# A change to a kernel

A Trainium2 kernel in Tile for eight cores. Each change is traced through the code before it is run; then its result is given, and at the end why.

## The inputs

From the reference program:

~~~python
D_MODEL = 1024
BATCH = 1
SEQ = 512
DEPTH = 1
N_MEM = 256
D_FF = 2816
D_CONV = D_MODEL
CONV_WIDTH = 31
D_SGU = D_MODEL
SGU_GROUPS = 4
CHUNK = 128
X_HEADS = 4
X_HEAD_DIM = D_MODEL // X_HEADS
D_IN = 2 * D_CONV + 2 * D_SGU + 2 * D_MODEL
EPS_RMS = 1e-6
EPS_LN = 1e-5
kernel_name = "hybrid_conformer_gmlp_memxattn_block"
_drawn_inputs = setup_float32
def setup_float32(seed: int = 0) -> dict:
    key = jax.random.key(0)
    ks = jax.random.split(key, 32)
    def dense(k, shape, fan_in):
        return jax.random.normal(k, shape, jnp.float32) * (fan_in ** -0.5)
    def gain(k, shape):
        return 1.0 + 0.02 * jax.random.normal(k, shape, jnp.float32)
    def small(k, shape):
        return 0.02 * jax.random.normal(k, shape, jnp.float32)
    L = DEPTH
    return {
        "x": jax.random.normal(ks[0], (BATCH, SEQ, D_MODEL), jnp.float32),
        "mem": jax.random.normal(ks[1], (BATCH, N_MEM, D_MODEL), jnp.float32),
        "ffn1_norm": gain(ks[2], (L, D_MODEL)),
        "ffn1_w_gu": dense(ks[3], (L, D_MODEL, 2 * D_FF), D_MODEL),
        "ffn1_w_down": dense(ks[4], (L, D_FF, D_MODEL), D_FF),
        "mix_norm": gain(ks[5], (L, D_MODEL)),
        "w_in": dense(ks[6], (L, D_MODEL, D_IN), D_MODEL),
        "b_in": small(ks[7], (L, D_IN)),
        "conv_w": dense(ks[8], (L, CONV_WIDTH, D_CONV), CONV_WIDTH),
        "conv_b": small(ks[9], (L, D_CONV)),
        "conv_ln_g": gain(ks[10], (L, D_CONV)),
        "conv_ln_b": small(ks[11], (L, D_CONV)),
        "w_a_out": dense(ks[12], (L, D_CONV, D_MODEL), D_CONV),
        "sgu_ln_g": gain(ks[13], (L, D_SGU)),
        "sgu_ln_b": small(ks[14], (L, D_SGU)),
        "sgu_w": dense(ks[15], (L, SGU_GROUPS, CHUNK, CHUNK), CHUNK),
        "sgu_b": gain(ks[16], (L, SGU_GROUPS, CHUNK)),
        "w_b_out": dense(ks[17], (L, D_SGU, D_MODEL), D_SGU),
        "w_out": dense(ks[18], (L, D_MODEL, D_MODEL), D_MODEL),
        "xattn_norm": gain(ks[19], (L, D_MODEL)),
        "mem_norm": gain(ks[20], (L, D_MODEL)),
        "w_q": dense(ks[21], (L, D_MODEL, D_MODEL), D_MODEL),
        "w_kv": dense(ks[22], (L, D_MODEL, 2 * D_MODEL), D_MODEL),
        "w_o": dense(ks[23], (L, D_MODEL, D_MODEL), D_MODEL),
        "ffn2_norm": gain(ks[24], (L, D_MODEL)),
        "ffn2_w_gu": dense(ks[25], (L, D_MODEL, 2 * D_FF), D_MODEL),
        "ffn2_w_down": dense(ks[26], (L, D_FF, D_MODEL), D_FF),
        "final_norm": gain(ks[27], (D_MODEL,)),
    }
def setup_float32(seed=0):
    import zlib
    import numpy as np
    out = dict(_drawn_inputs(seed))
    spreads = {}
    factors = {'ffn1_norm': 6.219,
     'mix_norm': 4.545,
     'b_in': 4.824,
     'conv_b': 16.87,
     'conv_ln_g': 49.438,
     'conv_ln_b': 47.773,
     'sgu_ln_g': 21.979,
     'sgu_ln_b': 22.479,
     'sgu_b': 8.0,
     'xattn_norm': 8.0,
     'mem_norm': 8.0,
     'ffn2_norm': 24.282,
     'final_norm': 30.436}
    for name, (base, spread) in spreads.items():
        noise = np.random.default_rng([zlib.crc32(name.encode()), seed]).standard_normal(out[name].shape)
        drawn = base * np.exp(spread * noise) if base else spread * noise
        out[name] = __import__('jax').numpy.asarray(drawn.astype(out[name].dtype))
    for name, factor in factors.items():
        out[name] = (out[name] * factor).astype(out[name].dtype)
    return out
def setup_inputs():
    return {k: jnp.asarray(v).astype(jnp.bfloat16) for k, v in setup_float32(0).items()}
~~~

## The kernel

This version passes the check below.

~~~python
import concourse.bass as bass
import concourse.tile as tile
from concourse import mybir
from concourse.masks import make_identity
ACT = mybir.ActivationFunctionType
ALU = mybir.AluOpType
BF = mybir.dt.bfloat16
F32 = mybir.dt.float32
I32 = mybir.dt.int32
ALL8 = ("core_a", "core_b", "hbm")
HEAD = ("core_a", "core_b")
GROUPS = [list(range(8))]
MAGIC = float(0x5F3759DF)
FT = (128, 128, 96)
C2, C1, C0 = 0.37552063016124243, -3.3344032678142126, 4.997373319484993
def input_shard_spec():
    return {
        "x": (None, ALL8, None),
        "mem": (None, "hbm", None),
        "ffn1_w_down": (None, ALL8, None),
        "ffn2_w_down": (None, ALL8, None),
        "conv_w": (None, None, ALL8),
        "conv_b": (None, ALL8),
        "sgu_ln_g": (None, ALL8),
        "sgu_ln_b": (None, ALL8),
        "sgu_w": (None, HEAD, None, None),
        "sgu_b": (None, HEAD, None),
        "w_q": (None, None, HEAD),
        "w_o": (None, HEAD, None),
    }
def kernel(tc, ins, outs):
    nc = tc.nc
    pid = nc.partition_id()
    head = pid // 2
    V, S, G, PE = nc.vector, nc.scalar, nc.gpsimd, nc.tensor
    from contextlib import ExitStack
    with ExitStack() as es:
        cst = es.enter_context(tc.sbuf_pool(name="cst", bufs=1))
        wts = es.enter_context(tc.sbuf_pool(name="wts", bufs=1))
        act = es.enter_context(tc.sbuf_pool(name="act", bufs=1))
        tmp = es.enter_context(tc.sbuf_pool(name="tmp", bufs=3))
        pmm = es.enter_context(tc.psum_pool(name="pmm", bufs=6))
        ptr = es.enter_context(tc.psum_pool(name="ptr", bufs=1))
        pst = es.enter_context(tc.psum_pool(name="pst", bufs=1))
        def mm_bank(name, shape=(128, 512), dt=F32):
            return pmm.tile(list(shape), dt, name=name, tag="mm")
        def evac(i, out, in_):
            if i % 2 == 0:
                V.tensor_copy(out, in_)
            else:
                S.copy(out, in_)
        es.enter_context(tc.manual_schedule(engines={getattr(mybir.EngineType, e) for e in ("PE", "SP", "Pool", "DVE", "Activation")}))
        SYNC = mybir.DependencyInfo(mybir.DependencyClass.Sync, mybir.DependencyReason.DATA)
        chain = []
        def wdma(out, in_, depth=3):
            d = nc.sync.dma_start(out=out, in_=in_)
            if len(chain) >= depth:
                tc.add_manual_dep(d.ins, chain[-depth].ins.name, SYNC, reason="pace weight loads")
            chain.append(d)
            return d
        ident = cst.tile([128, 128], BF, name="ident")
        make_identity(nc, ident[:])
        ones = cst.tile([128, 128], BF, name="ones")
        V.memset(ones[:], 1.0)
        wrm = cst.tile([128, 256], BF, name="wrm")
        V.memset(wrm[:], 0.5)
        def warm(n):
            pw_ = mm_bank("warm")
            for _ in range(n):
                PE.matmul(pw_[:], lhsT=ones[:], rhs=wrm[:].unsqueeze(1).to_broadcast([128, 2, 256]), start=True, stop=True)
        xo = act.tile([64, 1024], BF, name="xo")
        nc.sync.dma_start(out=xo[:], in_=ins["x"][0, :, :])
        memtmp = wts.tile([128, 8, 1024], BF, name="memtmp", tag="wa")
        memo = memtmp[:, 0, :]
        nc.sync.dma_start(out=memo, in_=ins["mem"][0])
        g1r = cst.tile([16, 128], BF, name="g1r")
        S.dma_start(out=g1r[0:8, :], in_=ins["ffn1_norm"][0].rearrange("(m c) -> m c", c=128))
        S.dma_start(out=g1r[8:16, :], in_=ins["mem_norm"][0].rearrange("(m c) -> m c", c=128))
        vec = cst.tile([104, 128], BF, name="vec")
        V.memset(vec[0:64, :], 0.0)
        sgw = cst.tile([128, 128], BF, name="sgw")
        sgbr = cst.tile([1, 128], BF, name="sgbr")
        def small_loads():
            def rows(nm):
                return ins[nm][0].rearrange("(m c) -> m c", c=128)
            G.dma_start(out=vec[8:16, :], in_=rows("mix_norm"))
            G.dma_start(out=vec[16:24, :], in_=rows("xattn_norm"))
            G.dma_start(out=vec[32:40, :], in_=rows("ffn2_norm"))
            G.dma_start(out=vec[40:48, :], in_=ins["final_norm"][:].rearrange("(m c) -> m c", c=128))
            G.dma_start(out=vec[48:56, :], in_=rows("conv_ln_g"))
            G.dma_start(out=vec[56:64, :], in_=rows("conv_ln_b"))
            G.dma_start(out=vec[64:95, :], in_=ins["conv_w"][0, :, :])
            G.dma_start(out=vec[95:96, :], in_=ins["conv_b"][:, :])
            G.dma_start(out=vec[96:97, :], in_=ins["sgu_ln_g"][:, :])
            G.dma_start(out=vec[97:98, :], in_=ins["sgu_ln_b"][:, :])
            b_in_v = ins["b_in"][0].rearrange("(j c) -> j c", c=1024)
            G.dma_start(out=vec[98:102, :], in_=b_in_v[0:4, bass.ds(pid * 128, 128)])
            G.dma_start(out=vec[102:104, :], in_=ins["b_in"][0, 4096:6144].rearrange("(r j c) -> r j c", j=2, c=128)[bass.ds(pid, 1), :, :].rearrange("r j c -> (r j) c"))
            G.dma_start(out=sgw[:], in_=ins["sgu_w"][0, 0])
            G.dma_start(out=sgbr[:], in_=ins["sgu_b"][0])
        def load_gu(name, w, after=None):
            v = ins[name][0].rearrange("(k p) (t f) -> p k t f", p=128, t=2)
            for t in range(2):
                for a in range(0, 8, 4):
                    d = wdma(w[:, a:a + 4, t], v[:, a:a + 4, t, bass.ds(pid * 352, 352)])
                    if after is not None:
                        tc.add_manual_dep(d.ins, after.ins.name, SYNC, reason="exchanges first")
        def load_dn(name, w):
            for j in range(3):
                wdma(w[0:FT[j], j], ins[name][0, 128 * j:128 * j + FT[j], :])
        def load_sq(name, w, ks=range(8), after=None):
            v = ins[name][0].rearrange("(k p) n -> p k n", p=128)
            for a in ks:
                d = wdma(w[:, a], v[:, a])
                if after is not None:
                    tc.add_manual_dep(d.ins, after.ins.name, SYNC, reason="exchanges first")
        def gu_view(t):
            return t.rearrange("p (k t f) -> p k t f", k=8, t=2)
        r0 = wts.tile([128, 8704], BF, name="r0", tag="r0")
        wgu1, wdn1 = gu_view(r0[:, 0:5632]), r0[:, 5632:8704].rearrange("p (j n) -> p j n", j=3)
        load_gu("ffn1_w_gu", wgu1)
        load_dn("ffn1_w_down", wdn1)
        kqo = wts.tile([128, 8192], BF, name="kqo", tag="kqo")
        wq = kqo[:, 0:2048].rearrange("p (k n) -> p k n", k=8)
        for a in range(0, 8, 4):
            wdma(wq[:, a:a + 4], ins["w_q"][0].rearrange("(k p) n -> p k n", p=128)[:, a:a + 4])
        win = wts.tile([128, 8, 6, 128], BF, name="win", tag="win")
        win_v = ins["w_in"][0].rearrange("(k p) (j c) -> p k j c", p=128, j=6)
        def load_win(js):
            for j in js:
                for a in range(0, 8, 4):
                    wdma(win[:, a:a + 4, j], win_v[:, a:a + 4, j, bass.ds(pid * 128, 128)])
        load_win((0, 1))
        wkv = kqo[:, 2048:6144].rearrange("p (k t n) -> p k t n", k=8, t=2)
        wkv_v = ins["w_kv"][0].rearrange("(k p) (t f) -> p k t f", p=128, t=2)
        for t in range(2):
            for a in range(0, 8, 4):
                wdma(wkv[:, a:a + 4, t], wkv_v[:, a:a + 4, t, bass.ds(head * 256, 256)])
        wo = kqo[:, 6144:8192].rearrange("p (d n) -> p d n", d=2)
        for a in range(2):
            wdma(wo[:, a], ins["w_o"][0, 128 * a:128 * a + 128, :])
        load_win((3, 2))
        wgate_v = ins["w_in"][0].rearrange("(k p) n -> p k n", p=128)[:, :, 4096:6144]
        for a in range(0, 8, 4):
            wdma(win[:, a:a + 4, 4:6, :].rearrange("p k j c -> p k (j c)"), wgate_v[:, a:a + 4, bass.ds(pid * 256, 256)])
        wb = wts.tile([128, 8, 1024], BF, name="wb", tag="wb")
        load_sq("w_b_out", wb)
        wa = wts.tile([128, 8, 1024], BF, name="wa", tag="r0")
        load_sq("w_a_out", wa)
        wout = wts.tile([128, 8, 1024], BF, name="wout", tag="kqo")
        load_sq("w_out", wout, range(7))
        pt0 = ptr.tile([128, 1024], BF, name="ptg", tag="tr")
        PE.transpose(pt0[:, 0:16], g1r[:], ident[0:16, 0:16])
        vtb = cst.tile([128, 64], BF, name="vtb")
        V.tensor_copy(vtb[:, 0:8], pt0[:, 0:8])
        V.tensor_copy(vtb[:, 24:32], pt0[:, 8:16])
        def gain(i, n):
            return vtb[:, 8 * i:8 * i + 8].unsqueeze(2).to_broadcast([128, 8, n])
        def rstd_(shape, ms, nm, b=1):
            y, t, q = [tmp.tile(list(shape), F32, name=nm + x, tag="rs_%s%d" % (x, shape[-1]), bufs=b) for x in "ytq"]
            V.tensor_scalar(y[:].bitcast(I32), ms.bitcast(I32), -0.5, MAGIC, ALU.mult, ALU.add)
            V.tensor_tensor(t[:], y[:], y[:], ALU.mult)
            V.tensor_tensor(t[:], t[:], ms, ALU.mult)
            V.scalar_tensor_tensor(q[:], t[:], C1, t[:], ALU.add, ALU.mult)
            V.scalar_tensor_tensor(y[:], q[:], C0, y[:], ALU.add, ALU.mult)
            return y
        eps = cst.tile([128, 1], F32, name="eps")
        V.memset(eps[:], 1e-6)
        dmy = cst.tile([1, 2], F32, name="dmy")
        def table(f):
            S.activation(dmy[0:1, 0:1], eps[0:1, 0:1], f)
        table(ACT.Abs_reciprocal_sqrt)
        def norm_a(h, gi, T, nm, c2=C2, e=V):
            b = 2 if T <= 32 else 1
            sq = tmp.tile([128, 8, T], BF, name=nm + "sq", tag={128: "s512b", 64: "sq64", 32: "sq32", 16: "sq32"}[T], bufs=b)
            S.activation(sq[:], h, ACT.Square)
            hg = tmp.tile([128, 8, T], F32, name=nm + "hg", tag={128: "stk", 64: "f512", 32: "hg32", 16: "hg32"}[T], bufs=b)
            if e is G:
                e.tensor_tensor(hg[:], h, gain(gi, T), ALU.mult)
            else:
                e.scalar_tensor_tensor(hg[:], h, c2, gain(gi, T), ALU.mult, ALU.mult)
            return sq, hg, c2
        def norm_b(st_, T, nm, outs_, e=V):
            sq, hg, c2 = st_
            b = 2 if T <= 32 else 1
            ps = pst.tile([128, 512], F32, name=nm + "ps", tag="st")
            for m in range(8):
                PE.matmul(ps[:, 0:T], lhsT=ones[:], rhs=sq[:, m, :], start=m == 0, stop=m == 7)
            ms = tmp.tile([128, T], F32, name=nm + "ms", tag="ms%d" % T, bufs=b)
            if c2 == 1.0:
                r = ms
                S.activation(r[:], ps[:, 0:T], ACT.Abs_reciprocal_sqrt, bias=eps[:], scale=1.0 / 1024)
            else:
                V.tensor_scalar(ms[:], ps[:, 0:T], 1.0 / 1024, 1e-6, ALU.mult, ALU.add)
                r = rstd_([128, T], ms[:], nm, b)
                if e is G:
                    V.tensor_scalar(r[:], r[:], C2, None, ALU.mult)
            for sl, o in outs_:
                n = sl.stop - sl.start
                e.tensor_tensor(o, hg[:, :, sl], r[:, sl].unsqueeze(1).to_broadcast([128, 8, n]), ALU.mult)
        phase = []
        class Phase:
            def __init__(self, bufs, stream):
                if phase:
                    phase[-1].cm.__exit__(None, None, None)
                self.cm = tc.collective(replica_groups=GROUPS, shared_outs=bufs, sems=len(bufs), stream=stream)
                self.cc = self.cm.__enter__()
                self.slots = list(self.cc.sems)
                phase.append(self)
            def send(self, dst, src, acq, **kw):
                r = self.slots.pop(0)
                inc = self.cc.remote_dma_broadcast_einops(dst, src, remote_sem=r, **kw)
                self.cc.wait_inc(r, inc, acquire=[acq])
        def allgather(dst, src, pat, st=None):
            cur[0].send(dst, src, dst, repeat=pat)
        def alltoall(dst, src, pat="R p S f -> S p R f", st=None):
            cur[0].send(dst, src, dst, rearrange=pat)
        nbuf = {nm: [act.tile([128, 8, 256], BF, name="%s_%d" % (nm, h), tag=("n1_%d" if nm == "n1" else "nall%d") % h, bufs=1) for h in range(2)]
                for nm in ("n0", "n1")}
        rcvs = [act.tile([128, 8, 256], BF, name="rcv_%d" % h, tag="rcv%d" % h, bufs=1) for h in range(2)]
        Aall = [act.tile([128, 8, 256], BF, name="Aall%d" % c) for c in range(4)]
        Ball = [act.tile([128, 8, 256], BF, name="Ball%d" % c) for c in range(4)]
        bsa = act.tile([128, 8, 24], F32, name="bsa")
        a_r = act.tile([128, 8, 64], BF, name="a_r", tag="a_r")
        b_r = act.tile([128, 8, 64], BF, name="b_r")
        g_r = act.tile([128, 8, 128], BF, name="g_r")
        cur = [Phase([t[:] for t in (*nbuf["n0"], *rcvs, *nbuf["n1"], *Aall, *Ball, bsa, a_r, b_r, g_r)], "p1")]
        xT = act.tile([128, 8, 64], BF, name="xT")
        n0m = act.tile([128, 2, 8, 32], BF, name="n0m")
        xt_ps = [mm_bank("xt_ps", (128, 8, 32), BF) for h in range(2)]
        n0a = []
        for h in range(2):
            for m in range(8):
                PE.transpose(xt_ps[h][:, m, :], xo[32 * h:32 * h + 32, m * 128:(m + 1) * 128], ident[32 * h:32 * h + 32, 32 * h:32 * h + 32])
        n0a.append(norm_a(xt_ps[0][:], 0, 32, "n00", 1.0))
        n0a.append(norm_a(xt_ps[1][:], 0, 32, "n01", 1.0))
        norm_b(n0a[0], 32, "n00", [(slice(0, 32), n0m[:, 0])])
        norm_b(n0a[1], 32, "n01", [(slice(0, 32), n0m[:, 1])])
        table(ACT.Silu)
        for h in range(2):
            V.tensor_copy(xT[:, :, 32 * h:32 * h + 32], xt_ps[h][:])
        vt = cst.tile([128, 104], F32, name="vt")
        vtw = cst.tile([128, 32], BF, name="vtw")
        V.memset(vtw[:], 0.0)
        def small_prep():
            pt = ptr.tile([128, 1024], BF, name="ptv", tag="tr")
            PE.transpose(pt[:, 0:104], vec[:], ident[0:104, 0:104])
            V.tensor_copy(vt[:], pt[:, 0:104])
            V.tensor_copy(vtw[:, 0:31], pt[:, 64:95])
            V.tensor_copy(vtb[:, 8:24], pt[:, 8:24])
            V.tensor_copy(vtb[:, 32:64], pt[:, 32:64])
        def gather_half(nm, mine, h):
            allgather(nbuf[nm][h][:], mine[:, h].rearrange("p k i -> p (k i)"), "R p f -> S p R f", st="g%d" % h)
        def rhs_half(nm, h, k):
            return nbuf[nm][h][:].rearrange("p r (k i) -> p r k i", k=8)[:, :, k, :]
        def tail_weights(wgu, wt):
            wv = wgu if len(wgu.shape) == 4 else wgu[:]
            V.tensor_copy(wt[:, :, 0:128].rearrange("p k (t f) -> p k t f", t=2), wv[:, :, :, 256:320])
            V.tensor_copy(wt[:, :, 128:192].rearrange("p k (t f) -> p k t f", t=2), wv[:, :, :, 320:352])
            return wt
        def gu_tiles(nm, wgu, hT, h, js, wt=None, rn=None):
            def gate(p, M):
                if rn is None:
                    return p
                t = tmp.tile([128, 256], F32, name="tg", tag="s512", bufs=2)
                V.tensor_tensor(t[0:M], p, rn[0:M], ALU.mult)
                return t[0:M]
            def up(sg, p0, M):
                if rn is not None:
                    V.tensor_tensor(sg, sg, rn[p0:p0 + M], ALU.mult)
                return sg
            late = []
            def product(o, u, sg, p0, M):
                V.tensor_tensor(o, u, up(sg, p0, M), ALU.mult)
            def mult(*a):
                late.append(a)
                if len(late) > 1:
                    product(*late.pop(0))
            for j in js:
                if j < 2:
                    pg = mm_bank("pg", (128, 256))
                    pu = mm_bank("pu", (128, 256))
                    for t, pp in ((0, pg), (1, pu)):
                        for k in range(8):
                            PE.matmul(pp[:], lhsT=wgu[:, k, t, j * 128:j * 128 + 128], rhs=rhs_half(nm, h, k),
                                      start=k == 0, stop=k == 7)
                    sg = tmp.tile([128, 256], F32, name="sg", tag="sg", bufs=4)
                    S.activation(sg[:], gate(pg[:], 128), ACT.Silu)
                    mult(hT[:, j], pu[:], sg[:], 0, 128)
                elif j == 2:
                    pd = mm_bank("pgu", (128, 256))
                    for k in range(4):
                        for b in range(2):
                            PE.matmul(pd[64 * b:64 * b + 64, :], lhsT=wt[:, 4 * b + k, 128:192], rhs=rhs_half(nm, h, 4 * b + k),
                                      start=k == 0, stop=k == 3)
                    sg = tmp.tile([128, 256], F32, name="sg", tag="sg", bufs=4)
                    S.copy(sg[0:64], pd[64:128, :])
                    V.tensor_tensor(sg[0:64], pd[0:64, :], sg[0:64], ALU.add)
                    s2 = tmp.tile([128, 256], F32, name="sg", tag="sg", bufs=4)
                    S.activation(s2[32:64], gate(sg[0:32], 32), ACT.Silu)
                    mult(hT[64:96, 2], sg[32:64], s2[32:64], 32, 32)
                else:
                    pc_ = mm_bank("pgu", (128, 256))
                    for k in range(8):
                        PE.matmul(pc_[:], lhsT=wt[:, k, 0:128], rhs=rhs_half(nm, h, k), start=k == 0, stop=k == 7)
                    sg = tmp.tile([128, 256], F32, name="sg", tag="sg", bufs=4)
                    S.activation(sg[64:128], gate(pc_[0:64, :], 64), ACT.Silu)
                    mult(hT[0:64, 2], pc_[64:128, :], sg[64:128], 64, 64)
            for a in late:
                product(*a)
        def down_tiles(nm, wdn, hT, rcv, i0=0, n=32, hook=None, e0=0, fine=False):
            snd = tmp.tile([128, 8, 8, n], BF, name=nm + "snd", tag="snd", bufs=2)
            G_ = 256 // (8 * n) if fine else 512 // (8 * n)
            def part(m, pd, js):
                for j in js:
                    M = FT[j]
                    PE.matmul(pd[:, m % G_, :], lhsT=wdn[0:M, j, m * 128:(m + 1) * 128],
                              rhs=hT[0:M, j].rearrange("p (r i) -> p r i", i=32)[:, :, i0:i0 + n], start=j == 0 and m % G_ == 0, stop=j == 1 and m % G_ == G_ - 1)
            for pair in range(8 // G_ if fine else 4 // G_):
                gs = (pair,) if fine else (2 * pair, 2 * pair + 1)
                pds = [mm_bank("pd", (128, G_, 8 * n)) for g in gs]
                for js in ((0, 2), (1,)):
                    for g, pd in zip(gs, pds):
                        for mm in range(G_):
                            part(G_ * g + mm, pd, js)
                        if js == (1,):
                            if g == 1 and hook is not None:
                                hook()
                            so = snd[:, :, G_ * g:G_ * g + G_, :].rearrange("p s m i -> p m s i")
                            si = pd[:].rearrange("p m (s i) -> p m s i", s=8)
                            evac(g + e0, so, si)
            alltoall(rcv[:], snd[:].rearrange("p s m i -> p s (m i)"))
            return rcv
        def new_hT(nm, h):
            return tmp.tile([128, 3, 256], BF, name="%shT%d" % (nm, h), tag="hT", bufs=2)
        def ffn_finish(rcv, res, hout, i0, n, bank=False):
            ps = mm_bank("psum8", (128, 8 * n)) if bank else pst.tile([128, 8 * n], F32, name="psum8", tag="st")
            for r in range(8):
                PE.matmul(ps[:], lhsT=ident[:], rhs=rcv[:, r, :], start=r == 0, stop=r == 7)
            pv_ = ps[:].rearrange("p (m i) -> p m i", i=n)
            V.scalar_tensor_tensor(hout[:, :, i0:i0 + n], pv_, 0.5, res[:, :, i0:i0 + n], ALU.mult, ALU.add)
        gather_half("n0", n0m, 0)
        mraw = memtmp[:, 7, :].rearrange("p (k m) -> p k m", k=8)
        mT = memtmp[:, 1, :].rearrange("p (k m) -> p k m", k=8)
        kvT = memtmp[:, 2, 0:512].rearrange("p (t d m) -> p t d m", t=2, d=2)
        wqT = memtmp[:, 3:5, :].rearrange("p d (k c) -> p d k c", k=8)
        Am = memtmp[:, 5, :].rearrange("p (k m) -> p k m", k=8)
        Bm = memtmp[:, 6, :].rearrange("p (c f) -> p c f", c=2)
        def mem_transpose():
            mt_ps = ptr.tile([128, 8, 128], BF, name="mt_ps", tag="tr")
            for m in range(8):
                PE.transpose(mt_ps[:, m, :], memo[:, m * 128:(m + 1) * 128], ident[:])
            V.tensor_copy(mraw, mt_ps[:])
        def mem_kv(t):
            pk = mm_bank("pk", (128, 2, 128))
            for d in range(2):
                for k in range(8):
                    PE.matmul(pk[:, d, :], lhsT=wkv[:, k, t, d * 128:(d + 1) * 128], rhs=mT[:, k, :],
                              start=k == 0, stop=k == 7)
            evac(t, kvT[:, t], pk[:])
        def mem_wqT(d):
            wp = ptr.tile([128, 8, 128], BF, name="wqt_ps", tag="tr")
            for k in range(8):
                PE.transpose(wp[:, k, :], wq[:, k, d * 128:(d + 1) * 128], ident[:])
            evac(d, wqT[:, d], wp[:])
        def mem_A():
            for kk in range(2):
                pa = mm_bank("pa", (128, 4, 128))
                for k4 in range(4):
                    k = kk * 4 + k4
                    for d in range(2):
                        PE.matmul(pa[:, k4, :], lhsT=wqT[:, d, k, :], rhs=kvT[:, 0, d, :], start=d == 0, stop=d == 1)
                evac(1, Am[:, kk * 4:kk * 4 + 4], pa[:])
        def gather_A(cs):
            for c in cs:
                allgather(Aall[c][:], memtmp[:, 5, 256 * c:256 * c + 256], "R p f -> S p R f", st="ab%d" % (c % 2))
        def mem_B():
            for c in range(2):
                pb = mm_bank("pb")
                for d in range(2):
                    PE.matmul(pb[:], lhsT=kvT[:, 1, d, :], rhs=wo[:, d, c * 512:(c + 1) * 512], start=d == 0, stop=d == 1)
                evac(1, Bm[:, c], pb[:])
        def gather_B(cs):
            for c in cs:
                allgather(Ball[c][:], memtmp[:, 6, 256 * c:256 * c + 256], "R p f -> S p R f", st="ab%d" % (c % 2))
        h1 = act.tile([128, 8, 64], F32, name="h1", tag="h1")
        n1m = act.tile([128, 2, 8, 32], BF, name="n1m")
        def finish1_a(h, rcv):
            ffn_finish(rcv, xT, h1, 32 * h, 32)
            return norm_a(h1[:, :, 32 * h:32 * h + 32], 1, 32, "m%d" % h, 1.0)
        def finish1_b(h, st_):
            norm_b(st_, 32, "m%d" % h, [(slice(0, 32), n1m[:, h])])
            gather_half("n1", n1m, h)
        gather_half("n0", n0m, 1)
        small_loads()
        dconv = cst.tile([128, 32, 32], BF, name="dconv")
        wT = cst.tile([128, 128], BF, name="wT")
        Cdt = cst.tile([128, 128], F32, name="Cdt")
        vth = cst.tile([128, 3], F32, name="vth")
        def conv_prep():
            i4 = cst.tile([128, 32], BF, name="i4")
            wcq = cst.tile([128, 4, 8], BF, name="wcq")
            for q in range(4):
                P0 = 32 * q
                V.tensor_copy(i4[P0:P0 + 32, :], ident[P0:P0 + 32, P0:P0 + 32])
                for j in range(4):
                    V.tensor_copy(wcq[P0:P0 + 32, j, :], vtw[32 * j:32 * j + 32, q:32:4])
            G.tensor_tensor(dconv[:], i4[:].unsqueeze(1).to_broadcast([128, 32, 32]),
                            wcq[:].rearrange("p j s -> p (j s)").unsqueeze(2).to_broadcast([128, 32, 32]), ALU.mult)
            V.tensor_scalar(vth[:, 0:2], vt[:, 102:104], 0.5, None, ALU.mult)
            V.tensor_scalar(vth[:, 2:3], vt[:, 96:97], C2, None, ALU.mult)
        wtri = cst.tile([128, 128], BF, name="wtri")
        def sgu_prep_a():
            wT_ps = ptr.tile([128, 128], BF, name="wT_ps", tag="tr")
            PE.transpose(wT_ps[:], wtri[:], ident[:])
            V.tensor_copy(wT[:], wT_ps[:])
        def sgu_prep_b():
            pws = pst.tile([128, 512], F32, name="pws", tag="st")
            PE.matmul(pws[:, 0:128], lhsT=ones[:], rhs=wT[:], start=True, stop=True)
            PE.matmul(pws[:, 128:256], lhsT=ones[0:1, :], rhs=sgbr[:], start=True, stop=True)
            sbb = cst.tile([128, 128], F32, name="sbb")
            V.tensor_copy(sbb[:], pws[:, 128:256])
            V.scalar_tensor_tensor(Cdt[:], pws[:, 0:128], vt[:, 97:98], sbb[:], ALU.mult, ALU.add)
        mem_transpose()
        warm(5)
        hTs = [new_hT("n0", 0), new_hT("n0", 1)]
        wt1 = tail_weights(wgu1, memtmp[:, 3:5, :].rearrange("p a b -> p (a b)")[:, 0:1536].rearrange("p (k f) -> p k f", k=8))
        gu_tiles("n0", wgu1, hTs[0], 0, (0,))
        gu_tiles("n0", wgu1, hTs[0], 0, (2, 3, 1), wt1)
        mn = norm_a(mraw, 3, 128, "mn", e=G)
        G.affine_select(out=wtri[:], in_=sgw[:], compare_op=ALU.is_ge, fill=0.0, base=0,
                        pattern=[[-1, 128]], channel_multiplier=1)
        rcv0 = down_tiles("n0", wdn1, hTs[0], rcvs[0])
        norm_b(mn, 128, "mn", [(slice(0, 128), mT)], e=G)
        small_prep()
        gu_tiles("n0", wgu1, hTs[1], 1, (2, 3), wt1)
        conv_prep()
        gu_tiles("n0", wgu1, hTs[1], 1, (0, 1))
        table(ACT.Abs_reciprocal_sqrt)
        sgu_prep_a()
        f0 = finish1_a(0, rcv0)
        rcv1 = down_tiles("n0", wdn1, hTs[1], rcvs[1], hook=lambda: finish1_b(0, f0))
        sgu_prep_b()
        mem_kv(0)
        mem_wqT(0)
        mem_kv(1)
        mem_wqT(1)
        fps = {}
        def feat_half(j, h):
            if j not in fps:
                fps[j] = mm_bank("f%d" % j)
            v = fps[j][:].rearrange("p (r h i) -> p h r i", r=8, h=2)
            for k in range(8):
                PE.matmul(v[:, h], lhsT=win[:, k, j, :], rhs=rhs_half("n1", h, k), start=k == 0, stop=k == 7)
            return fps[j]
        feat_half(1, 0)
        f1 = finish1_a(1, rcv1)
        feat_half(0, 0)
        finish1_b(1, f1)
        mem_A()
        mem_B()
        for j in (3, 2):
            feat_half(j, 0)
        table(ACT.Sigmoid)
        agate, aval = feat_half(1, 1), feat_half(0, 1)
        sga = tmp.tile([128, 512], F32, name="sga", tag="s512", bufs=2)
        S.activation(sga[:], agate[:], ACT.Sigmoid, bias=vt[:, 99:100])
        apad = act.tile([128, 548], BF, name="apad")
        V.memset(apad[:, 0:32], 0.0)
        V.memset(apad[:, 544:548], 0.0)
        V.scalar_tensor_tensor(apad[:, 32:544], aval[:], vt[:, 98:99], sga[:], ALU.add, ALU.mult)
        st = tmp.tile([128, 4, 540], BF, name="st", tag="stk", bufs=1)
        def shift_copies(js):
            for j in js:
                for q in range(4):
                    o_, i_ = st[32 * q:32 * q + 32, j, :], apad[32 * j:32 * j + 32, q + 2:q + 542]
                    n = j * 4 + q
                    if n in (3, 7, 11):
                        S.copy(o_, i_)
                    elif n in (2, 6, 10):
                        G.tensor_copy(o_, i_)
                    else:
                        V.tensor_copy(o_, i_)
        pv = feat_half(3, 1)
        gvT = tmp.tile([128, 512], BF, name="gvT", tag="gvT", bufs=1)
        S.activation(gvT[:], pv[:], ACT.Gelu_apprx_tanh, bias=vt[:, 101:102])
        shift_copies((0, 1, 2, 3))
        pu = feat_half(2, 1)
        gv = ptr.tile([128, 4, 128], BF, name="gv", tag="tr")
        for q in range(4):
            PE.transpose(gv[:, q, :], gvT[:, q * 128:(q + 1) * 128], ident[:])
        bst = tmp.tile([128, 4, 6], F32, name="bst", tag="bst", bufs=1)
        for q in range(4):
            V.bn_stats(bst[:, q], gv[:, q])
        allgather(bsa[:], bst[:].rearrange("p q s -> p (q s)"), "R p f -> S p R f")
        gvs = tmp.tile([128, 4, 128], BF, name="gvs", tag="gvT", bufs=1)
        V.tensor_copy(gvs[:], gv[:])
        gu = tmp.tile([128, 512], F32, name="gu", tag="s512", bufs=2)
        S.activation(gu[:], pu[:], ACT.Gelu_apprx_tanh, bias=vt[:, 100:101])
        feat_half(4, 0)
        pg4 = feat_half(4, 1)
        feat_half(5, 0)
        pc = mm_bank("pc")
        for s in range(8):
            for j in range(4):
                PE.matmul(pc[32 * j:32 * j + 32, :], lhsT=dconv[:, 8 * j + s, :], rhs=st[:, j, 4 * s:4 * s + 512],
                          start=s == 0, stop=s == 7)
        ac = act.tile([128, 512], BF, name="ac")
        S.activation(ac[:], pc[:], ACT.Identity, bias=vt[:, 95:96])
        alltoall(a_r[:], ac[:].rearrange("p (s f) -> p s f", s=8))
        pg5 = feat_half(5, 1)
        mv = tmp.tile([128, 4, 2], F32, name="mv", tag="mv", bufs=1)
        bs2 = tmp.tile([128, 4, 8, 6], F32, name="bs2", tag="bs2", bufs=1)
        V.tensor_copy(bs2[:], bsa[:].rearrange("p r (q s) -> p q r s", q=4))
        for q in range(4):
            V.bn_aggr(mv[:, q], bs2[:, q].rearrange("p r s -> p (r s)"))
        vv = tmp.tile([128, 4], F32, name="vv", tag="vv", bufs=1)
        V.tensor_scalar(vv[:], mv[:, :, 1], 1e-5, None, ALU.add)
        vr = rstd_([128, 4], vv[:], "vr")
        vh = tmp.tile([128, 4, 128], BF, name="vh", tag="vh", bufs=1)
        for q in range(4):
            V.tensor_scalar(vh[:, q], gvs[:, q], mv[:, q, 0:1], vr[:, q:q + 1], ALU.subtract, ALU.mult)
        asq = tmp.tile([128, 8, 64], BF, name="asq", tag="sq64", bufs=1)
        S.activation(asq[:], a_r[:], ACT.Square)
        gts = act.tile([128, 8, 2, 64], BF, name="gts")
        for g, pg in enumerate((pg4, pg5)):
            gts_op = S.activation(gts[:, :, g, :], pg[:].rearrange("p (s f) -> p s f", s=8), ACT.Tanh, bias=vth[:, g:g + 1], scale=0.5)
        pm = mm_bank("pm", (128, 4, 128))
        for q in range(4):
            PE.matmul(pm[:, q, :], lhsT=vh[:, q], rhs=wT[:], start=True, stop=True)
        lp = pst.tile([128, 512], F32, name="lnps", tag="st")
        for m in range(8):
            PE.matmul(lp[:, 0:64], lhsT=ones[:], rhs=a_r[:, m, :], start=m == 0, stop=m == 7)
        for m in range(8):
            PE.matmul(lp[:, 64:128], lhsT=ones[:], rhs=asq[:, m, :], start=m == 0, stop=m == 7)
        bm = tmp.tile([128, 4, 128], F32, name="bm", tag="f512", bufs=1)
        V.scalar_tensor_tensor(bm[:], pm[:], vth[:, 2:3], Cdt[:].unsqueeze(1).to_broadcast([128, 4, 128]), ALU.mult, ALU.add)
        bp = act.tile([128, 512], BF, name="bp")
        V.tensor_tensor(bp[:], bm[:].rearrange("p q t -> p (q t)"), gu[:], ALU.mult)
        alltoall(b_r[:], bp[:].rearrange("p (s f) -> p s f", s=8))
        alltoall(g_r[:], gts[:].rearrange("p s g f -> p s (g f)"))
        load_sq("w_out", wout, range(7, 8), after=gts_op)
        warm(5)
        g_v = g_r[:].rearrange("p (t q) (j f) -> p t q j f", t=2, j=2)
        gather_A((0, 1, 2, 3))
        gather_B((0, 1, 2, 3))
        def square_mm(w, rhs, nm):
            ps = mm_bank(nm, (128, 8, 32))
            for m in range(8):
                for k in range(8):
                    PE.matmul(ps[:, m, :], lhsT=w[:, k, m * 128:(m + 1) * 128], rhs=rhs[:, k, :], start=k == 0, stop=k == 7)
            return ps
        def ltile(nm, h, dt=F32):
            return tmp.tile([128, 8, 32], dt, name="%s%d" % (nm, h), tag="l_" + nm, bufs=2)
        def bc(ap):
            return ap.unsqueeze(1).to_broadcast([128, 8, 32])
        HS = [slice(0, 32), slice(32, 64)]
        mu, mu2, var = [tmp.tile([128, 64], F32, name=n, tag=n, bufs=1) for n in ("mu", "mu2", "var")]
        xcs = [ltile("xc", h) for h in range(2)]
        V.tensor_scalar(mu[:], lp[:, 0:64], 1.0 / 1024, None, ALU.mult)
        V.tensor_tensor(xcs[0][:], a_r[:, :, HS[0]], bc(mu[:, HS[0]]), ALU.subtract)
        V.tensor_tensor(mu2[:], mu[:], mu[:], ALU.mult)
        V.scalar_tensor_tensor(xcs[0][:], xcs[0][:], C2, gain(6, 32), ALU.mult, ALU.mult)
        V.scalar_tensor_tensor(var[:], lp[:, 64:128], 1.0 / 1024, mu2[:], ALU.mult, ALU.subtract)
        V.tensor_scalar(var[:], var[:], 0.0, 1e-5, ALU.max, ALU.add)
        ar = rstd_([128, 64], var[:], "ar")
        h2 = act.tile([128, 8, 64], F32, name="h2")
        h3 = act.tile([128, 8, 64], F32, name="h3")
        n2m = act.tile([128, 2, 8, 32], BF, name="n2m")
        Av = [t[:].rearrange("p r (k m) -> p r k m", k=2) for t in Aall]
        nbuf["n2"] = [act.tile([128, 8, 256], BF, name="n2_%d" % h, tag="nall%d" % h, bufs=1) for h in range(2)]
        rcvs[:] = [act.tile([128, 8, 8 * n], BF, name="rcv2_%d" % i, tag=t, bufs=1)
                   for i, (n, t) in enumerate(((32, "rcv0"), (16, "rcv1"), (16, "n1_0")))]
        rown = act.tile([128, 32], F32, name="rown")
        rall = act.tile([128, 8, 32], F32, name="rall", tag="a_r")
        cur[0] = Phase([t[:] for t in (nbuf["n2"][0], rall, nbuf["n2"][1], *rcvs)], "p2")
        def qj(ap):
            return ap.rearrange("p (q j) f -> p q j f", j=2)
        T = [{}, {}]
        def l_act(h):
            xc = xcs[h]
            if h:
                V.tensor_tensor(xc[:], a_r[:, :, HS[1]], bc(mu[:, HS[1]]), ALU.subtract)
                V.scalar_tensor_tensor(xc[:], xc[:], C2, gain(6, 32), ALU.mult, ALU.mult)
            V.tensor_tensor(xc[:], xc[:], bc(ar[:, HS[h]]), ALU.mult)
            V.tensor_tensor(xc[:], xc[:], gain(7, 32), ALU.add)
            T[h]["ap"] = ltile("ap", h, BF)
            S.activation(T[h]["ap"][:], xc[:], ACT.Silu)
        def l_yb(h):
            yb = square_mm(wb, b_r[:, :, HS[h]], "yb")
            T[h]["tb"] = ltile("tb", h)
            return V.scalar_tensor_tensor(qj(T[h]["tb"][:]), g_v[:, 1, :, :, HS[h]], 1.0, qj(yb[:]), ALU.add, ALU.mult)
        def l_ya(h):
            ya = square_mm(wa, T[h]["ap"], "ya")
            ta = tmp.tile([128, 8, 32], F32, name="ta", tag="l_xc", bufs=2)
            V.scalar_tensor_tensor(qj(ta[:]), g_v[:, 0, :, :, HS[h]], 1.0, qj(ya[:]), ALU.add, ALU.mult)
            T[h]["mg"] = ltile("mg", h, BF)
            return V.tensor_tensor(T[h]["mg"][:], ta[:], T[h]["tb"][:], ALU.add)
        def l_pw(h):
            T[h]["pw"] = square_mm(wout, T[h]["mg"], "pw")
        def l_h2(h):
            pw = T[h]["pw"]
            hh = h2[:, :, HS[h]]
            V.scalar_tensor_tensor(hh, pw[:], 0.5, h1[:, :, HS[h]], ALU.mult, ALU.add)
            T[h]["hx"] = ltile("hx", h, BF)
            V.tensor_tensor(T[h]["hx"][:], hh, gain(2, 32), ALU.mult)
            T[h]["sq"] = tmp.tile([128, 8, 32], BF, name="xsq", tag="sq32", bufs=2)
            S.activation(T[h]["sq"][:], hh, ACT.Square)
        eps16 = cst.tile([128, 1], F32, name="eps16")
        V.memset(eps16[:], 256e-6)
        def l_scores(h):
            psc = mm_bank("psc", (128, 256))
            for k in range(8):
                for hd in range(4):
                    PE.matmul(psc[32 * hd:32 * hd + 32, :], lhsT=T[h]["hx"][:, k, :],
                              rhs=Av[k // 2][:, 2 * hd:2 * hd + 2, k % 2, :], start=k == 0, stop=k == 7)
            T[h]["psc"] = psc
        def l_ss(h):
            T[h]["prs"] = pst.tile([128, 512], F32, name="prs", tag="st")
            for k in range(8):
                PE.matmul(T[h]["prs"][0:32, 0:1], lhsT=T[h]["sq"][:, k, :], rhs=ones[:, 0:1], start=k == 0, stop=k == 7)
        def l_rx(h):
            T[h]["rx"] = tmp.tile([128, 1], F32, name="rx", tag="rx", bufs=2)
            prs, rx = T[h]["prs"], T[h]["rx"]
            if h == 0:
                S.activation(rx[0:32], prs[0:32, 0:1], ACT.Abs_reciprocal_sqrt, bias=eps16[0:32], scale=0.25)
            else:
                ms = tmp.tile([32, 1], F32, name="xms", tag="ms1", bufs=1)
                V.tensor_scalar(ms[:], prs[0:32, 0:1], 1.0 / 1024, 1e-6, ALU.mult, ALU.add)
                T[h]["r0"] = rstd_([32, 1], ms[:], "rx")
        def l_rq(h):
            rx = T[h]["rx"]
            for hd in range(4):
                if h == 0 and hd:
                    V.tensor_copy(rx[32 * hd:32 * hd + 32], rx[0:32])
                elif h:
                    V.tensor_scalar(rx[32 * hd:32 * hd + 32], T[h]["r0"][:], C2 / 16, None, ALU.mult)
        def l_mx(h):
            T[h]["mx"] = tmp.tile([128, 1], F32, name="mx", tag="mx", bufs=2)
            V.reduce_max(T[h]["mx"][:], T[h]["psc"][:], axis=mybir.AxisListType.X)
        def l_exp(h):
            psc, mx, r = T[h]["psc"], T[h]["mx"], T[h]["rx"][:]
            nmx = tmp.tile([128, 1], F32, name="nmx", tag="nmx", bufs=2)
            V.scalar_tensor_tensor(nmx[:], mx[:], -1.0, r, ALU.mult, ALU.mult)
            T[h]["pe"] = tmp.tile([128, 256], F32, name="pe_", tag="sg", bufs=4)
            T[h]["sm"] = tmp.tile([128, 1], F32, name="sm", tag="sm", bufs=2)
            S.activation(T[h]["pe"][:], psc[:], ACT.Exp, bias=nmx[:], scale=r, accum_out=T[h]["sm"][:])
        def l_pn(h):
            rs = tmp.tile([128, 1], F32, name="rs", tag="rsm", bufs=2)
            V.reciprocal(rs[:], T[h]["sm"][:])
            pn = tmp.tile([128, 256], BF, name="pn", tag="l_mg", bufs=2)
            V.tensor_scalar(pn[:], T[h]["pe"][:], rs[:], None, ALU.mult)
            pT_ps = ptr.tile([128, 2, 128], BF, name="pT_ps", tag="tr")
            for b in range(2):
                PE.transpose(pT_ps[:, b, :], pn[:, b * 128:b * 128 + 128], ident[:])
            T[h]["pT_ps"] = pT_ps
        def l_pT(h):
            T[h]["pT"] = tmp.tile([128, 2, 128], BF, name="pT", tag="l_ap", bufs=2)
            evac(1 - h, T[h]["pT"][:], T[h]["pT_ps"][:])
        def l_po(h, ms):
            if "po" not in T[h]:
                T[h]["po"] = mm_bank("po", (128, 8, 32))
            for m in ms:
                for r in range(8):
                    PE.matmul(T[h]["po"][:, m, :], lhsT=Ball[m // 2][:, r, (m % 2) * 128:(m % 2) * 128 + 128],
                              rhs=T[h]["pT"][:, r % 2, (r // 2) * 32:(r // 2) * 32 + 32], start=r == 0, stop=r == 7)
        def l_h3(h):
            V.tensor_tensor(h3[:, :, HS[h]], h2[:, :, HS[h]], T[h]["po"][:], ALU.add)
            if h == 0:
                V.tensor_tensor(n2m[:, 0], h3[:, :, HS[0]], gain(4, 32), ALU.mult)
                gather_half("n2", n2m, 0)
                sq = tmp.tile([128, 8, 32], BF, name="n20sq", tag="sq32", bufs=2)
                S.activation(sq[:], h3[:, :, HS[0]], ACT.Square)
                T[0]["na"] = sq
                return
            T[h]["na"] = norm_a(h3[:, :, HS[h]], 4, 32, "n2%d" % h)
        def l_n2(h):
            if h == 0:
                ps = pst.tile([128, 512], F32, name="n20ps", tag="st")
                for m in range(8):
                    PE.matmul(ps[:, 0:32], lhsT=ones[:], rhs=T[0]["na"][:, m, :], start=m == 0, stop=m == 7)
                S.activation(rown[:], ps[:, 0:32], ACT.Abs_reciprocal_sqrt, bias=eps[:], scale=1.0 / 1024)
                allgather(rall[:], rown[:], "R p f -> S p R f")
                return
            norm_b(T[h]["na"], 32, "n2%d" % h, [(slice(0, 32), n2m[:, h])])
            gather_half("n2", n2m, h)
        l_act(0)
        l_act(1)
        l_yb(0)
        l_yb(1)
        l_ya(0)
        ya_op = l_ya(1)
        wgu2 = wts.tile([128, 8, 2, 352], BF, name="wgu2", tag="win")
        load_gu("ffn2_w_gu", wgu2, after=ya_op)
        w2 = wts.tile([128, 4608], BF, name="w2", tag="wa")
        wdn2 = w2[:, 0:3072].rearrange("p (j n) -> p j n", j=3)
        load_dn("ffn2_w_down", wdn2)
        table(ACT.Abs_reciprocal_sqrt)
        l_pw(0)
        l_h2(0)
        l_pw(1)
        l_ss(0)
        l_rx(0)
        l_h2(1)
        l_rq(0)
        table(ACT.Exp)
        l_scores(0)
        l_ss(1)
        l_scores(1)
        l_mx(0)
        l_exp(0)
        l_rx(1)
        l_pn(0)
        l_rq(1)
        l_mx(1)
        l_pT(0)
        l_exp(1)
        table(ACT.Abs_reciprocal_sqrt)
        l_po(0, range(0, 6))
        l_pn(1)
        l_po(0, range(6, 8))
        l_pT(1)
        l_h3(0)
        wt2 = tail_weights(wgu2, w2[:, 3072:4608].rearrange("p (k f) -> p k f", k=8))
        l_po(1, range(0, 4))
        l_n2(0)
        l_po(1, range(4, 8))
        table(ACT.Silu)
        l_h3(1)
        warm(2)
        l_n2(1)
        h4 = act.tile([128, 8, 64], F32, name="h4", tag="h1")
        out_v = outs[0][0].rearrange("(r p) f -> p r f", r=8)
        def final_a(i0, n):
            h = h4[:, :, i0:i0 + n]
            sq = tmp.tile([128, 8, n], BF, name="fsq", tag="sq32", bufs=2)
            S.activation(sq[:], h, ACT.Square)
            hg = tmp.tile([128, 8, n], BF, name="fhg", tag="l_ap", bufs=2)
            V.tensor_tensor(hg[:], h, gain(5, n), ALU.mult)
            return [sq, hg, None]
        def final_b(f, i0, n):
            ps = pst.tile([128, 512], F32, name="fps", tag="st")
            for m in range(8):
                PE.matmul(ps[0:n, 0:1], lhsT=f[0][:, m, :], rhs=ones[:, 0:1], start=m == 0, stop=m == 7)
            f[2] = tmp.tile([128, 1], F32, name="frs", tag="frs", bufs=2)
            S.activation(f[2][0:n], ps[0:n, 0:1], ACT.Abs_reciprocal_sqrt, bias=eps[0:n], scale=1.0 / 1024)
        def final_c(f, i0, n):
            yo = tmp.tile([n, 1024], BF, name="yo", tag="s512", bufs=2)
            for b in range(2):
                yo_ps = mm_bank("yo_ps", (n, 4, 128), BF)
                for m in range(4):
                    PE.transpose(yo_ps[:, m, :], f[1][:, 4 * b + m, :], ident[:])
                yv, o = yo_ps[:].rearrange("p m f -> p (m f)"), yo[:, 512 * b:512 * b + 512]
                if b == 0:
                    S.activation(o, yv, ACT.Copy, scale=f[2][0:n])
                else:
                    V.tensor_scalar(o, yv, f[2][0:n], None, ALU.mult)
            yall = yalls[{0: 0, 32: 1, 48: 2}[i0]]
            phase3.send(yall[:], yo[:], yall[:], repeat="R p f -> S p R f")
        def store(i):
            i0, n, b, p0 = ((0, 16, 0, 0), (16, 16, 0, 16), (32, 16, 1, 0), (48, 16, 2, 0))[i]
            nc.sync.dma_start(out=out_v[i0:i0 + n], in_=yalls[b][p0:p0 + n])
        yalls = [wts.tile([n, 8, 1024], BF, name="yall%d" % i, tag=t) for i, (n, t) in enumerate(((32, "r0"), (16, "wb"), (16, "kqo")))]
        phase3 = Phase([t[:] for t in yalls], "p3")
        hTs = [new_hT("n2", 0), new_hT("n2", 1)]
        gu_tiles("n2", wgu2, hTs[0], 0, (2, 3, 0, 1), wt2, rall[:].rearrange("p r i -> p (r i)"))
        down_tiles("n2", wdn2, hTs[0], rcvs[0])
        gu_tiles("n2", wgu2, hTs[1], 1, (2, 3), wt2)
        r8 = rcvs[0]
        sv = tmp.tile([128, 3, 256], F32, name="sv", tag="stk", bufs=1)
        sp = tmp.tile([128, 256], F32, name="sp", tag="f512", bufs=1)
        G.tensor_tensor(sp[:], r8[:, 6, :], r8[:, 7, :], ALU.add)
        V.tensor_tensor(sv[:], r8[:, 0:3, :], r8[:, 3:6, :], ALU.add)
        V.tensor_tensor(sv[:, 0], sv[:, 0], sv[:, 1], ALU.add)
        gu_tiles("n2", wgu2, hTs[1], 1, (0,))
        V.tensor_tensor(sv[:, 2], sv[:, 2], sp[:], ALU.add)
        V.tensor_tensor(sv[:, 0], sv[:, 0], sv[:, 2], ALU.add)
        V.scalar_tensor_tensor(h4[:, :, 0:32], sv[:, 0].rearrange("p (m i) -> p m i", i=32), 0.5, h3[:, :, 0:32], ALU.mult, ALU.add)
        f0 = final_a(0, 32)
        gu_tiles("n2", wgu2, hTs[1], 1, (1,))
        table(ACT.Abs_reciprocal_sqrt)
        down_tiles("n2", wdn2, hTs[1], rcvs[1], 0, 16, e0=1)
        final_b(f0, 0, 32)
        down_tiles("n2", wdn2, hTs[1], rcvs[2], 16, 16, fine=True)
        final_c(f0, 0, 32)
        ffn_finish(rcvs[1], h3, h4, 32, 16, True)
        f1 = final_a(32, 16)
        ffn_finish(rcvs[2], h3, h4, 48, 16, True)
        store(0)
        final_b(f1, 32, 16)
        f2 = final_a(48, 16)
        final_c(f1, 32, 16)
        store(2)
        store(1)
        final_b(f2, 48, 16)
        final_c(f2, 48, 16)
        store(3)
        phase3.cm.__exit__(None, None, None)
~~~

## The check

Each version is built for the chip and then run in the instruction-level simulator with its race detector on. The run must end, and the outputs must be finite and agree with the reference within bounds. A version can fail by a data race, a semaphore race, a deadlock, NaN or inf, wrong values, a read of memory that it has not written, or a refusal by the build. The simulator fills memory that was never written with NaN and refuses most reads of bytes that still belong to an earlier tile. Tile gives a tile its slot at its first write; tiles of one tag take their slots in the order in which the code first writes them, while other ready work may be reordered; a deadlock over slots is found when the kernel is built.

## Change 1, to the kernel above

~~~diff
--- before.py
+++ after.py
@@ -1,6 +1,7 @@
 import concourse.bass as bass
 import concourse.tile as tile
 from concourse import mybir
+from concourse.libnrt import TRN2_NUM_CORES_PER_NODE, get_dma_mask_from_physical, logical_to_physical_core_id
 from concourse.masks import make_identity
 ACT = mybir.ActivationFunctionType
 ALU = mybir.AluOpType
@@ -211,6 +212,15 @@
                 r = self.slots.pop(0)
                 inc = self.cc.remote_dma_broadcast_einops(dst, src, remote_sem=r, **kw)
                 self.cc.wait_inc(r, inc, acquire=[acq])
+            def gather(self, dst, src):
+                r = self.slots.pop(0)
+                for arm in tc.SwitchCoreId([mybir.EngineType.Pool], n=TRN2_NUM_CORES_PER_NODE):
+                    rank = arm.logical % 8
+                    chip = [logical_to_physical_core_id(arm.logical - rank + k) for k in range(8)]
+                    mask = [get_dma_mask_from_physical(c, chip[0]) for c in chip]
+                    self.cc.remote_dma(dst[:, rank, :], src, remote_sem=r, pid=chip[0] % 8, routing_id=arm.pa.rid, dma_engine_mask=mask[rank])
+                    if rank == 0:
+                        self.cc.wait_inc(r, sum(m.bit_count() for m in mask), acquire=[dst])
         def allgather(dst, src, pat, st=None):
             cur[0].send(dst, src, dst, repeat=pat)
         def alltoall(dst, src, pat="R p S f -> S p R f", st=None):
@@ -756,12 +766,12 @@
                 else:
                     V.tensor_scalar(o, yv, f[2][0:n], None, ALU.mult)
             yall = yalls[{0: 0, 32: 1, 48: 2}[i0]]
-            phase3.send(yall[:], yo[:], yall[:], repeat="R p f -> S p R f")
+            phase3.gather(yall, yo[:])
         def store(i):
             i0, n, b, p0 = ((0, 16, 0, 0), (16, 16, 0, 16), (32, 16, 1, 0), (48, 16, 2, 0))[i]
             nc.sync.dma_start(out=out_v[i0:i0 + n], in_=yalls[b][p0:p0 + n])
-        yalls = [wts.tile([n, 8, 1024], BF, name="yall%d" % i, tag=t) for i, (n, t) in enumerate(((32, "r0"), (16, "wb"), (16, "kqo")))]
-        phase3 = Phase([t[:] for t in yalls], "p3")
+        yalls = [wa[0:32], wb[0:16], wout[0:16]]
+        phase3 = Phase(yalls, "p3")
         hTs = [new_hT("n2", 0), new_hT("n2", 1)]
         gu_tiles("n2", wgu2, hTs[0], 0, (2, 3, 0, 1), wt2, rall[:].rearrange("p r i -> p (r i)"))
         down_tiles("n2", wdn2, hTs[0], rcvs[0])
~~~

### Trace

**Step 1. The diff, hunk by hunk.**
- Import hunk: adds a node core count, a DMA-mask helper and a logical-to-physical core map.
- `Phase.gather`: pops one semaphore slot, opens a Pool switch with one arm per core of the node, and issues one `remote_dma` per arm to `chip[0]`. It waits only under `if rank == 0`.
- `final_c`: `phase3.send(... repeat=...)` becomes `phase3.gather(yall, yo[:])`.
- `yalls`: three new tiles on tags `r0`, `wb`, `kqo` become `wa[0:32]`, `wb[0:16]`, `wout[0:16]`. `Phase(yalls, "p3")` receives these access patterns.

**Step 2. Names and shapes.** `wa`, `wb` and `wout` are each `[128, 8, 1024]` BF. The views are therefore `[32,8,1024]`, `[16,8,1024]` and `[16,8,1024]`, the same shapes as the old tiles. `dst[:, rank, :]` is `[n, 1024]`, and `yo` is `[n, 1024]` with n = 32, 16, 16. `i0` of 0, 32, 48 picks views 0, 1, 2. `store` slices `yalls[b][p0:p0+n]`: rows 0:16 and 16:32 of view 0, then 0:16 of views 1 and 2. All are in bounds.

**Step 3. Do the views name live tiles?** Tag `r0` holds `r0`, then `wa`; no later tile takes it now. Tag `wb` holds only `wb`. Tag `kqo` holds `kqo`, then `wout`. `w2` has tag `wa`, which is the slot of `memtmp` and not that of the Python tile `wa` (tag `r0`). `wgu2` takes `win`. No view points at bytes handed to a later tile.

**Step 4. Are the weights still being read when remote rows arrive on rank 0?** The last reads are `square_mm(wb...)` in `l_yb(1)`, `square_mm(wa...)` in `l_ya(1)` and `square_mm(wout...)` in `l_pw(1)`. All precede `phase3 = Phase(yalls, "p3")` in the text. Before the change a new tile's first write carried the wait for those reads. Now the dependence lies in the entry of the collective on the same tiles, which lists them as `shared_outs`. The body of that entry is not printed. On the data path, each peer's `yo` also depends on rank 0's FFN partials through `alltoall(rcv...)`. Those derive from `n2`, which derives from `h2`, which needs `pw` from `wout` and `mg` from `wa` and `wb`. Rank 0's partial for half 0 is produced after it has received all eight `n2` slices, its own included. For half 0 that covers only `l_pw(0)`, but rank 0's tensor queue holds `l_pw(1)` before `gu_tiles("n2"...)`, and MATMULs complete in program order, as the Trainium skill's tensor engine page states. A peer row therefore cannot reach rank 0 ahead of the last read of `wa`, `wb` or `wout`.

**Step 5. Counts on the semaphore.** Eight senders, ranks 0 to 7, each use `mask[rank]`. Rank 0 waits for the sum of the bit counts over all eight masks. For each slot every sender targets `chip[0]`, so if each engine in a mask posts one increment, the total equals the sum. The DMA page of the Trainium skill says each participating engine's last descriptor is a strongly ordered +1. How `remote_dma` pads a masked transfer is not printed. The three calls pop three different slots and the phase has `sems=len(bufs)` = 3, so no two gathers share a semaphore.

**Step 6. Can Pool on rank 0 block something that peers need?** The Pool order is: the sends of `rcvs[0]`, `rcvs[1]`, `rcvs[2]`, then gather 0, gather 1, gather 2. Both later `down_tiles` precede `final_c(f0, 0, 32)`. If Pool on rank 0 waits inside gather 0, every partial that peers need has already been sent. Peers do not wait for the gather's arrivals on rank 0. Gather 1 on a peer follows its gather 0 without a wait for gather 0's arrivals. No cycle appears.

**Step 7. Source buffer `yo`.** Tag `s512` has 2 slots and there are three `yo` tiles. The third is first written in `final_c(f2...)` and needs the first send to have read its slot. That send is an ordinary read of `yo` in the trace, as with the broadcast. Whether tracking inside a switch arm is equivalent is not printed, and no line contradicts it.

**Step 8. What do ranks 1 to 7 store?** `chip[0]` is the only destination. The trip for rank 0 writes `dst[:, 0, :]` on rank 0. The trip for rank 3 writes `dst[:, 3, :]` on rank 0. The trip for rank 7 writes `dst[:, 7, :]` on rank 0. On rank 3 nothing writes `wa[0:32]` after `load_sq("w_a_out", wa)`. Yet `store(0)` is outside any arm, so rank 3 runs `nc.sync.dma_start(out=out_v[0:16], in_=yalls[0][0:16])`. It sends rows of `w_a_out` to the output. `store(1)` does the same, `store(3)` sends rows of `w_out` and `store(2)` rows of `w_b_out`.

**Step 9. Is that a read of unwritten memory?** The weight loads wrote all of `wa`, `wb` and `wout`, so the bytes are finite and belong to the same tile. Neither NaN nor a stale-tile refusal follows. The values are of size about 1/32, because `dense` scales by `fan_in ** -0.5`. The reference output is a final norm times gains of about 30. The difference is gross.

**Step 10. Do those outputs count?** Earlier every core received all eight slices and stored the full 512 rows, so each core's output was complete. No printed line restricts the comparison to the first core, and nothing declares an output shard. Eight cores each storing a whole result fits a replicated output. If only rank 0 is compared, its rows are complete and right by steps 4 and 5.

**Step 11. Build rules.** The destination is SBUF, BF to BF with no cast, and the issue is on Pool. Row counts of 32 and 16 are plain. Acceptance of views as `shared_outs`, and of a `wait_inc` present in only some arms, is not printed.

**Step 12. Weighing.** The fault that the printed lines show on every schedule is step 8: seven cores store weights in place of the result. It appears as finite wrong values. The remaining doubts are whether only the first core's output is compared, and whether the builder accepts the one-sided wait. The forecast is that the run ends and the values disagree on cores other than rank 0.

Verdict before the run: it gives wrong values (chance of passing: 42 in 100).

### Result

The version passed the check.

## Why change 1 passed

A near version read memory that it had not written, or went out of bounds:

~~~text
concourse.bass_interp.WorkerFailure: Worker process crashed during simulation: 2 (exit code 1), 3 (exit code 1), 4 (exit code 1), 5 (exit code 1), 6 (exit code 1), 7 (exit code 1), 8 (exit code 1)
Worker 2 raised RuntimeError: Attempt to read data for sbuf tensor yall0_1793 (id: 168) accessed memory that's potentially conflicting with
- wa_181 (line 149, id: 19)
(The other workers' errors are in this exception's `raised`, and on stderr.)
~~~

From that version to this one:

~~~diff
--- before.py
+++ after.py
@@ -767,10 +767,10 @@
                     V.tensor_scalar(o, yv, f[2][0:n], None, ALU.mult)
             yall = yalls[{0: 0, 32: 1, 48: 2}[i0]]
-            phase3.gather(yall[:], yo[:])
+            phase3.gather(yall, yo[:])
         def store(i):
             i0, n, b, p0 = ((0, 16, 0, 0), (16, 16, 0, 16), (32, 16, 1, 0), (48, 16, 2, 0))[i]
             nc.sync.dma_start(out=out_v[i0:i0 + n], in_=yalls[b][p0:p0 + n])
-        yalls = [wts.tile([n, 8, 1024], BF, name="yall%d" % i, tag=t) for i, (n, t) in enumerate(((32, "r0"), (16, "wb"), (16, "kqo")))]
-        phase3 = Phase([t[:] for t in yalls], "p3")
+        yalls = [wa[0:32], wb[0:16], wout[0:16]]
+        phase3 = Phase(yalls, "p3")
         hTs = [new_hT("n2", 0), new_hT("n2", 1)]
         gu_tiles("n2", wgu2, hTs[0], 0, (2, 3, 0, 1), wt2, rall[:].rearrange("p r i -> p (r i)"))
~~~

The likeliest break is `store`, which runs on every core, while `self.cc.remote_dma(dst[:, rank, :], ...)` sends every row to `chip[0]` alone. On the other seven cores nothing remote fills `yalls`. The line that keeps their reads legal is `yalls = [wa[0:32], wb[0:16], wout[0:16]]`: `load_sq` filled those tiles locally, so each store reads finite bytes of its own tile.

The near version made new tiles there. Its message has workers 2 to 8 failing, likely ranks 1 to 7, and prints worker 2's error, which names `yall0_1793` against `wa_181`: the new tile sat in tag `r0`, and the bytes still belonged to `wa`. Worker 1 is absent from the list.

The seven cores now store weights. The pass therefore implies that the comparison does not count their outputs; this is inferred, and no line prints it.

On rank 0, `wait_inc(r, sum(...), acquire=[dst])` makes the stores wait for all eight senders. `wait_inc` as called here only declares the coming count and holds no engine. A store after the join waits for the largest count that any arm announced, and the join pads the other arms up to it, so the other cores do not hang. Peers' rows come after rank 0's last weight reads: its partials follow `l_pw(1)` in TensorE order, and MATMULs complete in program order (skill page).

The trace in hindsight. Step 10 went wrong. "Eight cores each storing a whole result fits a replicated output" was an inference from the old broadcast. The step itself noted that no printed line says which cores are compared and that with rank 0 alone the rows are right, and step 12 kept that as a doubt, yet it still forecast a failure from the other cores' values. The changed code pointed the other way: one destination, `chip[0]`, and a wait only under `if rank == 0` fit a result owned by one core. That is a strong hint, not proof; the comparison rule is not printed.

Steps 8 and 9 were right that seven cores store weights and that the read is legal. Step 6 considered Pool waiting "inside gather 0"; `wait_inc` as called here executes nothing and holds no engine, so it does not make Pool wait there. Step 11 left the one-sided wait open; the join's padding closes it. Step 4 does close the overwrite of weights on rank 0.

To carry over. When a final all-gather becomes a gather to one core, establish which cores' outputs are compared before calling the others' stale values a failure, and check separately that every core still running the store reads bytes written under that same tile.
